# A change to a kernel

A Trainium2 kernel in raw Bass. Each change is traced through the code before it is run; then its result is given, and at the end why.

## The inputs

From the reference program:

~~~python
D_MODEL = 1024
BATCH = 1
SEQ = 256
DEPTH = 2
DEC_BATCH = 8
DEC_SEQ = 1
PAST_LEN = 2048
PAGE_SIZE = 128
N_EVEN = (DEPTH + 1) // 2
N_ODD = DEPTH // 2
ALPHA = (2 * DEPTH) ** 0.25
BETA = (8 * DEPTH) ** -0.25
LN_EPS = 1e-5
MIX_WIDTH = D_MODEL
A_HEADS = 4
A_DK = 128
A_DV = 128
A_WIDTH = A_HEADS * A_DV
A_CHUNK = 64
B_WIDTH = MIX_WIDTH - A_WIDTH
POOL_SIZES = (2, 4, 8, 16)
B_GROUPS = len(POOL_SIZES)
B_GW = B_WIDTH // B_GROUPS
POOL_CTX = max(POOL_SIZES) - 1
IN_A_WIDTH = 2 * A_HEADS * A_DK + 2 * A_WIDTH + B_WIDTH
C_HEADS = 16
C_KV_HEADS = 2
C_GROUP = C_HEADS // C_KV_HEADS
C_HD = 64
WINDOW = 128
C_SCALE = C_HD ** -0.5
IN_C_WIDTH = (C_HEADS + 2 * C_KV_HEADS) * C_HD
N_MEM = 256
M_HEADS = 4
M_HD = D_MODEL // M_HEADS
M_SCALE = M_HD ** -0.5
PEER_HEADS = 8
N_KEYS = 128
N_EXPERTS = N_KEYS * N_KEYS
PEER_DQ = 256
PEER_TOPK = 16
PEER_BLOCK = 128
kernel_name = 'hybrid_hgrn2_pool_swa_peer_step'
F32 = jnp.float32
~~~

The reference program's inputs, by name, type and shape:

~~~text
x_prompt: float32 [1, 256, 1024]
x_sample: float32 [8, 1, 1024]
mem_prompt: float32 [1, 256, 1024]
state_hgrn: float32 [1, 8, 4, 128, 128]
state_pool: float32 [1, 8, 15, 512]
cache_swa_k: float32 [1, 8, 128, 2, 64]
cache_swa_v: float32 [1, 8, 128, 2, 64]
cache_mem_k: float32 [2, 8, 256, 4, 256]
cache_mem_v: float32 [2, 8, 256, 4, 256]
w_in_a: float32 [1, 1024, 2560]
hgrn_gamma: float32 [2, 512]
hgrn_norm_g: float32 [1, 512]
pool_w: float32 [1, 4, 128, 128]
pool_scale: float32 [1, 512]
w_out_a: float32 [1, 1024, 1024]
w_in_c: float32 [1, 1024, 1280]
attn_sinks: float32 [1, 16]
w_out_c: float32 [1, 1024, 1024]
mem_wq: float32 [2, 1024, 1024]
mem_wkv: float32 [2, 1024, 2048]
mem_wo: float32 [2, 1024, 1024]
peer_wq: float32 [2, 1024, 2048]
peer_subkeys: float32 [2, 8, 2, 128, 128]
peer_u: float32 [2, 16384, 1024]
peer_v: float32 [2, 16384, 1024]
ln_g: float32 [2, 3, 1024]
ln_b: float32 [2, 3, 1024]
~~~

## The kernel

This version passes the check below. Parts that the changes do not touch are left out, as marked.

~~~python
from contextlib import ExitStack
import concourse.bass as bass
from concourse import mybir
F32 = mybir.dt.float32
F32R = mybir.dt.float32r
F16 = mybir.dt.float16
U32 = mybir.dt.uint32
ALU = mybir.AluOpType
ACT = mybir.ActivationFunctionType
AX = mybir.AxisListType.X
P = 128
D = 1024
DC = D // P
TP = 256
TS = 8
T = TP + TS
TX = T + 2
LAYERS = 2
ALPHA = float((2 * LAYERS) ** 0.25)
# ... lines 20 to 22 left out
CHUNK = 64
LEVELS = tuple(1 << i for i in range(6))
POOL_SIZES = (2, 4, 8, 16)
CTX = 15
KV = 2
# ... lines 28 to 30 left out
MHD = 256
NMEM = 256
PH = 8
TOPK = 16
NKEYS = 128
LOWEST = -3.0e38
SLOTS = 4
# ... lines 38 to 46 left out
        step = Step(nc, io, top)
# ... lines 48 to 61 left out
class Step:
    def __init__(self, nc, io, top):
        self.nc, self.io = nc, io
        self.sb = lambda name, shape, dt=F32, ctx=top: ctx.enter_context(nc.sbuf_tensor(name, shape, dt))
        self.ring, self.ring_lo = self.pair("slab_ring", [P, SLOTS, D], "slab_ring_lo", [P, SLOTS, DC, P])
        self.x = self.sb("x_T", [P, DC, T])
        self.const = self.sb("constants", [P, C_END])
        self.ln = self.sb("ln_scale_shift", [P, LAYERS * 3, 2, DC])
        self.operand_at = (nc.sbuf_base + 31) // 32 * 32
        self.own, operand_hi = self.pair("sample_own_rows", [P, DC * T], "operand_hi", [P, DC, T])
        self.mixed, operand_lo = self.pair("mixed_T", [P, DC, T], "operand_lo", [P, DC, T])
# ... lines 73 to 78 stand in the diff
        self.product_done = nc.alloc_semaphore("projection_product_done")
        self.slab_hi_ready = nc.alloc_semaphore("projection_slab_hi_ready")
        self.slab_lo_ready = [nc.alloc_semaphore(f"projection_slab_lo{g}_ready") for g in range(2)]
        self.half_product_done = nc.alloc_semaphore("projection_half_product_done")
        self.split_number = {}
        self.mixed_split = (None, None)
        self.u_split = nc.alloc_semaphore("u_half_slab_split")
        self.u_product = nc.alloc_semaphore("u_half_product_done")
        self.v_split = nc.alloc_semaphore("v_half_slab_split")
        self.stored = nc.alloc_semaphore("outputs_stored")
        self.constants_ready = nc.alloc_semaphore("constants_ready")
        self.vector_done = nc.alloc_semaphore("vector_instruction_done")
        self.scalar_done = nc.alloc_semaphore("scalar_instruction_done")
        self.gpsimd_done = nc.alloc_semaphore("gpsimd_instruction_done")
# ... lines 93 to 95 left out
        self.hidden = nc.dram_tensor("decoded_hidden", (P, NKEYS * TS), F32, kind="Internal").ap()
        self.slabs = []
        kinds = {"projection": 0, "u": 0, "v": 0}
        for layer in range(LAYERS):
# ... lines 100 to 106 left out
        self.used = 0
        self.loaded = 0
    def pair(self, name, shape, name_r, shape_r, ctx=None):
        address = (self.nc.sbuf_base + 31) // 32 * 32
        one = self.sb(name, shape, ctx=ctx) if ctx else self.sb(name, shape)
        return one, self.nc.alloc_sbuf_tensor_at(name_r, shape_r, F32R, offset=address)
# ... lines 113 to 124 left out
    def sem(self, name):
        s = self.nc.alloc_semaphore(name)
        self.layer_sems.append(s)
        return s
    def link(self, engine, name, instruction, wait=True):
        sem = {"vector": self.vector_done, "scalar": self.scalar_done, "gpsimd": self.gpsimd_done}[name]
        self.count[name] += 1
        instruction.then_inc(sem, 1)
        if wait:
            engine.wait_ge(sem, self.count[name])
    def store(self, engine, dst, src):
        self.stores += 1
        engine.dma_start(dst, src).then_inc(self.stored, 16)
    def slot_free(self, sp, n):
        if n < SLOTS:
            return
# ... lines 141 to 148 stand in the diff
            self.slot_free(sp, n)
            sp.dma_start(self.ring[:, n % SLOTS, :], src[k]).then_inc(self.slab_ready[n % SLOTS], 16)
        self.loaded = max(self.loaded, min(end, len(self.slabs)))
    def wait_slab(self, engine, n):
        engine.wait_ge(self.slab_ready[n % SLOTS], 16 * (n // SLOTS + 1))
    def slab(self, n):
        return self.ring[:, n % SLOTS, :].rearrange("p (c m) -> p c m", c=DC)
    def product_count(self, n):
        assert self.slabs[n][0] == "projection"
        return self.slabs[n][1] + 1
    def open_attention(self, layer, ctx):
        self.attention_at = (self.nc.sbuf_base + 31) // 32 * 32
        self.q = self.sb(f"query_T{layer}", [P, DC, T], ctx=ctx)
        self.mem_k = self.sb(f"mem_k_T{layer}", [P, DC, NMEM], ctx=ctx)
        self.mem_v = self.sb(f"mem_v{layer}", [P, NMEM // P, D], ctx=ctx)
# ... lines 164 to 172 left out
    def load_values(self, sp, layer, b, part):
        sp.dma_start(self.cache[1][:, b], self.io["cache_v"][layer, b]).then_inc(self.values_loaded[part], 16)
    def store_result(self):
        nc, io = self.nc, self.io
# ... lines 177 to 194 left out
def split_low(step, engine, n, halves):
    nc, k = step.nc, step.split_number[n]
    for g in halves:
        cs = slice(g * HC, (g + 1) * HC)
        engine.wait_ge(step.slab_hi_ready, 2 * k + g + 1)
        (nc.gpsimd if engine is nc.gpsimd else nc.vector).tensor_tensor(
            step.ring_lo[:, n % SLOTS, cs], step.slab(n)[:, cs], step.slab_hi[:, (k + 1) % 2, cs].bitcast(F32),
            ALU.subtract).then_inc(step.slab_lo_ready[g], 1)
def slabs_split(step, pool, n, halves=(0,)):
    for g in halves:
        pool.wait_ge(step.slab_lo_ready[g], step.split_number[n] + 1)
def product(step, pe, n, bank, s_part=None, operand=None, width=T, between=None, s_from=0, s_ahead=None):
    nc, k = step.nc, step.split_number[n]
    xh, xl = operand or step.operand
    wh, wl = step.slab_hi[:, (k + 1) % 2], step.ring_lo[:, n % SLOTS]
# ... lines 210 to 219 left out
        last = nc.tensor.matmul(out, wl[:, c, :], xh[:, c, :], start=False, stop=(c == DC - 1))
# ... lines 221 to 227 left out
class Fold:
    def __init__(self, step, layer, which, count, room, split=0, chunks=0, operand=None, first_bank=3, mixed=(None, None)):
        self.operand, self.first_bank = operand or step.operand, first_bank
        self.mixed_written, self.ahead_split = mixed
        self.step, self.layer, self.which, self.count, self.split, self.chunks = step, layer, which, count, split, chunks
        self.base = step.used
# ... lines 234 to 237 left out
        part = lambda n, k: room[:, n * T:(n + k) * T]
# ... lines 239 to 266 left out
        step, nc = self.step, self.step.nc
# ... lines 268 to 292 left out
    def scalar(self, act, result, scale, after, before_last=None):
        step, nc = self.step, self.step.nc
        hi = step.operand[0]
        if not self.split:
            split_high(step, act, self.base)
        for c in range(self.chunks, DC):
            if self.mixed_written is not None:
                act.wait_ge(self.mixed_written, 2 * c + 2)
            nc.scalar.activation(hi[:, c, :], step.mixed[:, c, :], ACT.Copy).then_inc(self.mixed_hi, 1)
# ... lines 302 to 305 left out
        for j in range(DC):
            split_high(step, act, self.base + j + 2)
            act.wait_ge(self.res, j + 1)
            nc.scalar.activation(step.later[:, 0, j, 0:T], step.x[:, j, :], ACT.Identity,
                                 scale=self.g(j)).then_inc(self.scaled_hi, 1)
# ... lines 311 to 313 left out
        def columns(k):
            act.wait_ge(step.product_done, step.product_count(self.query + k))
            nc.scalar.activation(self.columns[:, k, :], step.ps[:, self.bank(k), T:TX], ACT.Copy,
                                 scale=scale).then_inc(self.cols, 1)
# ... lines 318 to 349 left out
    def vector(self, dve, result, scale, after, ready=None):
        step, nc = self.step, self.step.nc
        hi, lo = step.operand
# ... lines 353 to 412 left out
    def gpsimd(self, pool):
        step, nc = self.step, self.step.nc
        x = step.x
        for j in range(DC + self.count):
            if j >= self.split:
                split_low(step, pool, self.base + j, (0,))
            c = j - 2
            if 1 <= c < DC - 1:
                pool.wait_ge(self.res, c + 1)
                if c >= 2:
                    pool.wait_ge(self.added, c - 1)
                nc.gpsimd.tensor_tensor(self.total, self.total if c >= 2 else x[:, 0, :], x[:, c, :],
                                        ALU.add).then_inc(self.added, 1)
        slabs_split(step, pool, self.query + self.count - 1)
# ... lines 427 to 429 left out
def attention_to_peer_query(step, layer, block):
    nc, io, ps = step.nc, step.io, step.ps
    L = f"_{layer}"
# ... lines 433 to 435 left out
    first = Fold(step, layer, 0, DC, cv[:].rearrange("p b m d -> p (b m d)"), 2, CHUNKS_AHEAD if layer % 2 else 0,
# ... lines 437 to 439 left out
    step.big = at("expert_activations", [P, NKEYS, T], 0)
# ... lines 441 to 445 left out
    hi = at("cross_operand_hi", [P, DC, T], keys_at, F32R)
    lo = step.operand[1]
# ... lines 448 to 452 left out
    scale = MHD ** -0.5
# ... lines 454 to 459 left out
    with ExitStack() as c1:
        room = step.squares[:].rearrange("p c t -> p (c t)")[:, 0:2 * D]
        two = (step.split_number[second.base] + 1) % 2
# ... lines 463 to 531 left out
        s_hi = step.sem("u_hi_ready" + L)
# ... lines 533 to 753 left out
        self.step, self.base, self.mem, self.bank_of = step, base, mem, bank
# ... lines 755 to 774 left out
        step, nc = self.step, self.step.nc
# ... lines 776 to 783 left out
        step, nc = self.step, self.step.nc
# ... lines 785 to 788 left out
def hgrn_pool_mixer(step, layer):
    nc, io, ps = step.nc, step.io, step.ps
    H4 = HEADS_A
    NP, NS = H4 * TP, H4 * TS
    base = step.used
    with ExitStack() as ctx:
# ... lines 795 to 821 left out
        NB = 3
# ... lines 823 to 839 left out
        def difference(dve, i):
            if i >= NB:
                dve.wait_ge(s_pd, 2 + i - NB + 1)
            half = LEVELS[i]
# ... lines 844 to 867 left out
        with ExitStack() as c1, nc.Block("mixer_in", no_gpsimd_drain=True) as block:
# ... lines 869 to 872 left out
            s_cp = step.sem("chunk_copied")
# ... lines 874 to 919 left out
            def _(pe):
                def first_product():
                    wh, wl = step.slab_hi[:, 1], step.ring_lo[:, base % SLOTS]
# ... lines 923 to 1064 left out
        base = step.used
        with ExitStack() as c1, nc.Block("mixer_attention", no_gpsimd_drain=True) as block:
# ... lines 1067 to 1340 left out
            def _(dve):
# ... lines 1342 to 1386 left out
                first = tiles(kd)[:, :, 0, :]
# ... lines 1388 to 1428 left out
CHUNKS_AHEAD = 6
def window_mixer(step, layer, block):
    nc, io, ps = step.nc, step.io, step.ps
    base = step.used
    with ExitStack() as ctx:
# ... lines 1434 to 1447 left out
        PAIRS = TS * KV
# ... lines 1449 to 1453 left out
        with ExitStack():
            s_cp = step.sem("window_chunk_copied")
# ... lines 1456 to 1501 left out
        base = step.used
        with ExitStack() as c1:
# ... lines 1504 to 1533 left out
            s_xc = step.sem("window_mixed_chunk_hi_ready")
# ... lines 1535 to 1781 left out
def peer(step, layer, block, query):
    nc, io, ps = step.nc, step.io, step.ps
    L = f"_{layer}"
    with ExitStack() as ctx:
        step.sb("room_of_expert_activations" + L, [P, NKEYS, T], ctx=ctx)
        big = step.big
# ... lines 1788 to 1799 left out
        over, step.layer_sems = step.layer_sems, []
# ... lines 1801 to 1812 left out
def peer_up(step, layer, block, big, qT, scratch, query_part, row_index, row_gate, ahead):
    nc, io, ps = step.nc, step.io, step.ps
    L = f"_{layer}"
    base = step.used
    ub = step.slabs[base][1]
    query, keys_ready, s_xl, s_hi, first_hi = query_part
# ... lines 1819 to 1829 left out
    NB = 3
    GBANKS = 5
    iota = ps[:, 7, 0:P]
    with ExitStack() as c1:
        step.sb("room_of_u_hi" + L, [P, 4, HC, P], ctx=c1)
        hi, first_v_lo = ahead[2:4]
# ... lines 1836 to 1863 left out
        s_wh = step.sem("first_w_hi_ready" + L)
        wh, wl = ahead[0:2]
# ... lines 1866 to 1880 left out
        def _(pool):
            def split(i, s, first=False):
                for g in range(2):
                    pool.wait_ge(s_hi, 2 * (SLOTS * i + s) + g + 1)
                    buf = (2 * s + g) % 4
                    part = first_hi if first and s < 2 else hi
# ... lines 1887 to 1896 left out
        def _(pe):
# ... lines 1898 to 1918 left out
            def up(i, s, first):
# ... lines 1920 to 1924 left out
                part = first_hi if first and s < 2 else hi
                bank = ps[:, s % 2, 0:T]
                for g in range(2):
                    pe.wait_ge(step.u_split, 2 * (ub + SLOTS * i + s) + g + 1)
                    buf = (2 * s + g) % 4
# ... lines 1930 to 1977 left out
        def _(act):
            def high(i, s, g):
                if g == 0:
                    act.wait_ge(step.slab_ready[s], ready(i))
                act.wait_ge(step.u_product, half_done(SLOTS * i + s - 2, g))
                buf = (2 * s + g) % 4
                nc.scalar.activation(hi[:, buf], step.slab(s)[:, g * HC:(g + 1) * HC, :], ACT.Copy).then_inc(s_hi, 1)
# ... lines 1985 to 2024 left out
            for n in range(PLAIN, NKEYS):
# ... lines 2026 to 2037 left out
                if n == NKEYS - 2:
                    act.wait_ge(s_ga, GROUPS)
                    nc.scalar.activation(wh[:], big[:, 0, 0:TP], ACT.Copy).then_inc(s_wh, 1)
                    step.wait_slab(act, base + NKEYS)
                    for g in range(2):
                        nc.scalar.activation(hi[:, g], step.slab(v_slot)[:, chunks_of(g), :], ACT.Copy).then_inc(s_vh, 1)
        @block.vector
        def _(dve):
            link = lambda ins, wait=True: step.link(dve, "vector", ins, wait)
            rest = take(2 * PH * P).rearrange("p (k n) -> p k n", n=P)
# ... lines 2048 to 2053 left out
            part = take(PH * TOPK, U32).rearrange("p (h n) -> p h n", h=PH)
            partf = take(PH * TOPK).rearrange("p (h n) -> p h n", h=PH)
            cand2 = rest.rearrange("p k n -> p (k n)").rearrange("p (h n) -> p h n", h=PH)
            def route(t, heads, score, chosen):
# ... lines 2058 to 2107 left out
                nc.vector.tensor_copy(partf[:, 0, 0:1], part[:, 0, 0:1]).then_inc(s_rt, 1)
# ... lines 2109 to 2117 left out
            for t, (w, heads) in enumerate(((pick[:, 0, 2, :], PH), (pick[:, 1, 2, :], PH), (pick_s[:, 2, :], 1))):
# ... lines 2119 to 2123 left out
                nc.vector.tensor_tensor(w, w, d.unsqueeze(2).to_broadcast([P, heads, TOPK]), ALU.mult).then_inc(s_w, 1)
# ... lines 2125 to 2174 left out
            for n in range(PLAIN, NKEYS):
                gated = GROUP * groups_before(n)
                if gated:
                    dve.wait_ge(s_g, n + 1)
                    nc.vector.tensor_tensor(big[:, n, 0:gated], gelu_part[:, (n - FIRST_GATED) % 2, 0:gated],
                                            big[:, n, 0:gated], ALU.mult).then_inc(s_wm, 1)
# ... lines 2181 to 2186 left out
                if n == NKEYS - 2:
                    dve.wait_ge(s_wh, 1)
                    nc.vector.tensor_tensor(wl[:], big[:, 0, 0:TP], wh[:].bitcast(F32), ALU.subtract)
                    for g in range(2):
                        dve.wait_ge(s_vh, g + 1)
                        nc.vector.tensor_tensor(first_v_lo[:, chunks_of(g), :], step.slab(v_slot)[:, chunks_of(g), :],
                                                hi[:, g].bitcast(F32), ALU.subtract).then_inc(step.v_split, 1)
    step.used += NKEYS
# ... lines 2195 to 2206 stand in the diff
    room = step.squares[:].rearrange("p c t -> p (c t)")
    dense = room[:, 0:NKEYS * TS]
    own = room[:, 1536:1536 + NG * 32].rearrange("p (j n) -> p j n", n=32)
# ... lines 2210 to 2213 left out
                       room[:, 2062 + 20 * t:2063 + 20 * t], room[:, 2063 + 20 * t:2064 + 20 * t])
    flat = big[:].rearrange("p n t -> p (n t)")
    z = [flat[:, 0:D], flat[:, D:2 * D], flat[0:TS, 2 * D:3 * D]]
# ... lines 2217 to 2223 stand in the diff
        w_at = (nc.sbuf_base + 31) // 32 * 32
        wh = step.sb("w_hi" + L, [P, 2, TP], F32R, ctx=c1)
        wl = step.sb("w_lo" + L, [P, 2, TP], F32R, ctx=c1)
        v_at = step.operand_at + (w_at - step.operand_at) % SAME_PLACE
# ... lines 2228 to 2234 stand in the diff
        s_dense = step.sem("decoded_hidden_copied" + L)
        s_out = step.sem("decoded_hidden_stored" + L)
        s_hid = step.sem("decoded_hidden_gathered" + L)
# ... lines 2238 to 2244 left out
        s_ys = step.sem("decoded_output_ready" + L)
        s_xt = step.sem("x_tokens_transposed" + L)
        s_xc = step.sem("x_tokens_copied" + L)
        s_std = step.sem("decoded_deviation_ready" + L)
        s_var = step.sem("decoded_variance_ready" + L)
        def token_round(r):
            t, g = r // 2, r % 2
            a, b = TOKEN_TILES[t]
# ... lines 2253 to 2270 stand in the diff
        @block.gpsimd
        def _(pool):
            pool.wait_ge(step.v_split, 2 * vb + 2)
# ... lines 2274 to 2280 left out
            pool.wait_ge(step.u_product, 2 * (step.slabs[base - 1][1] + 1))
            fetch(1)
            fetch(3)
            pool.wait_ge(s_y, 2)
# ... lines 2285 to 2288 left out
                nc.gpsimd.indirect_dma_start(hidden[:, j:j + 1], None, hidden_of,
                                             bass.IndirectOffsetOnAxis(row_index[:, 1, j:j + 1], 0)).then_inc(s_hid, 16)
            pool.wait_ge(s_val, 1)
# ... lines 2292 to 2312 stand in the diff
                    nc.scalar.activation(dense.rearrange("p (n t) -> p n t", t=TS), big[:, :, TP:T],
                                         ACT.Copy).then_inc(s_dense, 1)
                if n == SUM_FROM:
                    act.wait_ge(s_val, NG // NB)
                    for g in range(2):
                        nc.scalar.activation(got[:, 0, g * HALF:(g + 1) * HALF], ps[:, 6 + g, :], ACT.Copy).then_inc(s_part, 1)
                for r in range(6):
                    if n == TOKENS_AT[r] + 1:
# ... lines 2321 to 2350 stand in the diff
                                         axis=AX).then_inc(s_tab, 1)
                if n == OWN_AT:
                    dve.wait_ge(s_hid, 16 * NG)
# ... lines 2354 to 2357 left out
                    nc.vector.tensor_tensor(own[:, :, 0:TS], hidden.unsqueeze(2).to_broadcast([P, NG, TS]),
                                            token_of.unsqueeze(1).to_broadcast([P, NG, TS]), ALU.mult).then_inc(s_own, 1)
                if n == SUM_FROM + 5:
                    dve.wait_ge(s_xc, 6)
                    dve.wait_ge(s_ys, 1)
                    link = lambda ins: step.link(dve, "vector", ins)
# ... lines 2364 to 2392 stand in the diff
                        v_hi, v_lo, w_hi, w_lo = first_hi[:, half], first_lo[:, half], ahead[0][:], ahead[1][:]
                    else:
                        v_hi, v_lo, w_hi, w_lo = hi[:, buf, :], lo[:, buf, :], wh[:, b, :], wl[:, b, :]
                    for t in range(2):
# ... lines 2397 to 2404 stand in the diff
                    for q in range(NB):
                        if g == 0:
                            pe.wait_ge(s_got[q], 16 * (m + 1))
                        last = nc.tensor.matmul(ps[32 * q:32 * q + 32, 6 + g, :], own[:, NB * m + q, :],
                                                got[:, q, g * HALF:(g + 1) * HALF], start=(m == 0), stop=(m == NG // NB - 1))
                last.then_inc(s_val, 1)
            def add_groups():
                pe.wait_ge(s_part, 2)
                for g in range(2):
                    last = nc.tensor.matmul(ps[0:TS, (4, 6)[g], :], group_of, got[:, 0, g * HALF:(g + 1) * HALF],
                                            start=True, stop=True)
                last.then_inc(s_ys, 1)
            def token_transposes(r):
                t, g, a, b = token_round(r)
                if r:
                    pe.wait_ge(s_xc, r)
# ... lines 2421 to 2448 stand in the diff
                        last = nc.tensor.matmul(bank, wh[:, b, ts], lo[:, buf, :], start=False, stop=(n == NKEYS - 1))
                        if n == NKEYS - 1:
                            last.then_inc(norm.tile_done, 1)
            norm.tensor(pe)
    step.used += NKEYS
KEEP_BUSY = 14
TOKEN_TILES = ((0, P), (P, TP), (TP, T))
class TokenNorm:
    FIRST_BANK = 4
    def __init__(self, step, layer, z, small, next_slab):
        self.step, self.layer, self.z, self.small, self.next_slab = step, layer, z, small, next_slab
        self.sub = layer * 3 + 2
        HALF = D // 2
        self.halves = [slice(g * HALF, (g + 1) * HALF) for g in range(2)]
        L = f"_{layer}"
# ... lines 2464 to 2467 left out
        self.sums = step.sem("residual_half_ready" + L)
# ... lines 2469 to 2487 left out
        step = self.step
# ... lines 2489 to 2493 left out
    def vector(self, dve):
        step, nc, z = self.step, self.step.nc, self.z
        xh, xl = step.operand
        link = lambda ins: step.link(dve, "vector", ins)
        def residual(t):
# ... lines 2499 to 2506 stand in the diff
                dve.wait_ge(self.sums, 2 * t + g + 1)
                last = nc.vector.bn_stats(stats[:, 6 * g:6 * g + 6], z[t][:, self.halves[g]])
            link(last)
# ... lines 2510 to 2522 left out
        nc.vector.tensor_scalar(z[1][:, self.halves[0]], z[1][:, self.halves[0]], mv[:, 0:1], std, ALU.subtract,
                                ALU.mult).then_inc(self.normed_v, 1)
        def low(c):
            dve.wait_ge(self.hi_a, c + 1)
            nc.vector.tensor_tensor(xl[:, 2 * c + 1, :], step.x[:, 2 * c + 1, :], xh[:, 2 * c + 1, :].bitcast(F32),
                                    ALU.subtract).then_inc(self.lo_v, 1)
        for c in range(DC // 2):
            j = 2 * c + 1
            dve.wait_ge(self.turned, j + 1)
            nc.vector.tensor_scalar(step.x[:, j, :], self.bank(j), self.g(j), self.b(j), ALU.mult, ALU.add).then_inc(self.xv, 1)
# ... lines 2533 to 2539 left out
    def tensor(self, pe):
        step, nc, z = self.step, self.step.nc, self.z
# ... lines 2542 to 2556 left out
        pe.wait_ge(self.sums, 4)
# ... lines 2558 to 2569 left out
        wh, wl = step.slab_hi[:, (k + 1) % 2], step.ring_lo[:, n % SLOTS]
# ... lines 2571 to 2582 left out
    def scalar(self, act):
        step, nc, z = self.step, self.step.nc, self.z
# ... lines 2585 to 2589 left out
        def normed(t, halves):
            stats, mv, std, shift = self.small(t)
            act.wait_ge(self.shift, t + 1)
            for g in halves:
                half = z[t][:, self.halves[g]]
                nc.scalar.activation(half, half, ACT.Identity, scale=std, bias=shift).then_inc(self.normed_a, 1)
# ... lines 2596 to 2603 left out
        for c in range(DC // 2):
            j = 2 * c
            act.wait_ge(self.turned, j + 1)
            nc.scalar.activation(step.x[:, j, :], self.bank(j), ACT.Identity, scale=self.g(j), bias=self.b(j)).then_inc(self.xa, 1)
            if self.next_slab is not None:
                act.wait_ge(self.xv, c + 1)
                nc.scalar.activation(xh[:, j + 1, :], step.x[:, j + 1, :], ACT.Copy).then_inc(self.hi_a, 1)
    def gpsimd(self, pool):
        step, nc = self.step, self.step.nc
        xh, xl = step.operand
        if self.next_slab is None:
            return
        split_low(step, pool, self.next_slab, (0, 1))
        split_low(step, pool, self.next_slab + 1, (0, 1))
        for c in range(DC // 2):
            pool.wait_ge(self.hi_v, c + 1)
            nc.gpsimd.tensor_tensor(xl[:, 2 * c, :], step.x[:, 2 * c, :], xh[:, 2 * c, :].bitcast(F32),
                                    ALU.subtract).then_inc(self.lo_p, 1)
        pool.wait_ge(self.lo_p, DC // 2)
_PROJ_COUNTS = (20 + 16 + 8 + 8 + 8 + 16, 12 + 16 + 8 + 8 + 8 + 16)
_OUTS = {
# ... lines 2625 to 2629 left out
    "mem_k_out": (LAYERS, P, DC, NMEM), "mem_v_out": (LAYERS, P, NMEM // P, D),
# ... lines 2631 to 2653 left out
def kernel(**inputs):
# ... lines 2655 to 2660 left out
    def slabs(w):
# ... lines 2662 to 2677 left out
    part = [w[:, i * 512:(i + 1) * 512] for i in (0, 1, 3, 2, 4)]
    first = (part, [wc[:, :nq]] + dup)
    outs = (a["w_out_a"][0], a["w_out_c"][0])
    cols = []
    for layer in range(LAYERS):
# ... lines 2683 to 2700 left out
    io = {k: nc.dram_tensor(f"in_{k}", v.shape, F32, kind="ExternalInput").ap() for k, v in arrays.items()}
    for k, shape in _OUTS.items():
        io[k] = nc.dram_tensor(f"out_{k}", shape, F32, kind="ExternalOutput").ap()
# ... lines 2704 to 2721 left out
~~~

## The check

Each version is built for the chip and then run in the instruction-level simulator with its race detector on. The run must end, and the outputs must be finite and agree with the reference within bounds. A version can fail by a data race, a semaphore race, a deadlock, NaN or inf, wrong values, a read of memory that it has not written, or a refusal by the build. The simulator fills memory that was never written with NaN and refuses most reads of bytes that still belong to an earlier tile. The race detector takes semaphore waits and drains, with what follows from them, as order. Queue order serves between TensorE's matmuls and transposes, except in the row-tile case below; on another engine it does not order a compute instruction's write after an earlier compute instruction's read, whatever the distance. It also counts as data races, when nothing orders them, two engines on one PSUM bank and 32-partition quadrant, reads included; two matmuls from different row tiles of one tiling mode into one bank and quadrant; and two Pool instructions in which different Q7 cores both read or both write the same 16 partitions, the cores being counted from each operand's start partition. A wait on an engine's compute instruction covers its earlier compute instructions. Most reads of SBUF or PSUM bytes last written under another tensor's name are refused, padding included.

## Change 1, to the kernel above

~~~diff
--- before.py
+++ after.py
@@ -73,6 +73,7 @@
         self.operand = (operand_hi, operand_lo)
         self.operand_end = nc.sbuf_base
         self.later = None
+        self.squares_at = (nc.sbuf_base + 31) // 32 * 32
         self.squares, self.slab_hi = self.pair("squares", [P, DC, T], "slab_hi", [P, 2, DC, P])
         self.ps = top.enter_context(nc.psum_tensor("banks", [P, 8, 512], F32))
         self.slab_ready = [nc.alloc_semaphore(f"slab_ready{s}") for s in range(SLOTS)]
@@ -141,8 +142,10 @@
         kind, k = self.slabs[n - SLOTS][:2]
         if kind == "projection":
             sp.wait_ge(self.product_done, k + 1)
+        elif kind == "u":
+            sp.wait_ge(self.u_product, 2 * (k + 1))
         else:
-            sp.wait_ge(self.u_product if kind == "u" else self.v_split, 2 * (k + 1))
+            sp.wait_ge(self.v_split, 2 * (k // NKEYS * SINGLES + single(k % NKEYS) + 1))
     def load_until(self, sp, end):
         for n in range(self.loaded, min(end, len(self.slabs))):
             _, _, src, k = self.slabs[n]
@@ -2195,12 +2198,30 @@
     return s_g, s_wm
 FIRST_GATED = next(n for n in range(NKEYS) if groups_before(n))
 SAME_PLACE = 512
-OWN_AT, VALUES_AT, SUM_FROM, UNROLLED = 10, (12, 18), 22, 32
+OWN_AT, VALUES_AT, SUM_FROM = 10, (12, 18), 22
+DECODED_STD_AT, DECODED_NORM_AT = 30, 31
+PAIRS_FROM, PAIRS_END = 32, 124
+PAIRS = (PAIRS_END - PAIRS_FROM) // SLOTS
+SINGLES = NKEYS - 2 * PAIRS
+def in_pair(n):
+    return PAIRS_FROM <= n < PAIRS_END and n % SLOTS < 2
+def single(n):
+    assert not in_pair(n)
+    if n < PAIRS_FROM:
+        return n
+    if n >= PAIRS_END:
+        return n - 2 * PAIRS
+    return n - 2 * ((n - PAIRS_FROM) // SLOTS + 1)
+ACT_OF = {"a11": 0, "a12": 1, "a22": 2, "s3": 3, "s1": 4, "s2": 5, "s4": 6}
+VAL_OF = {"t1": 0, "t3": 1, "t2": 2, "t4": 3, "b11": 4, "b21": 5, "b22": 6}
+PAIR_PRODUCTS = (("a11", "b11", 4), ("a12", "b21", 0), ("s4", "b22", 1), ("s1", "t1", 5), ("s3", "t3", 7), ("s2", "t2", 6),
+                 ("a22", "t4", 2))
+PER_PAIR = len(PAIR_PRODUCTS)
 def peer_down(step, layer, block, big, row_index, row_gate, ahead, s_read, s_gated, over):
     nc, io, ps = step.nc, step.io, step.ps
     L = f"_{layer}"
     base = step.used
-    vb = step.slabs[base][1]
+    vb = layer * SINGLES
     HALF = D // 2
     NG = TOPK // 2
     NB = 4
@@ -2217,7 +2238,9 @@
     FREED = -(-3 * D // T)
     TOKENS_AT = (13, 16, 19, 21, 23, 25)
     norm = TokenNorm(step, layer, z, small, base + NKEYS if layer + 1 < LAYERS else None)
+    big_at = step.attention_at
     with ExitStack() as c1:
+        got_at = (nc.sbuf_base + 31) // 32 * 32
         got = step.sb("gathered_rows" + L, [P, NB, D], ctx=c1)
         first_hi = ahead[2][:, 0:2].rearrange("p b c m -> p (b c m)")
         first_lo = ahead[3][:].rearrange("p c m -> p (c m)")
@@ -2228,7 +2251,31 @@
         assert v_at + 2 * 4 * HALF * 4 <= step.operand_end
         hi, lo = (nc.alloc_sbuf_tensor_at(f"v_{name}" + L, [P, 4, HALF], F32R, offset=v_at + k * 4 * HALF * 4)
                   for k, name in enumerate(("hi", "lo")))
+        parts_at = step.squares_at
+        wp = nc.alloc_sbuf_tensor_at("pair_w_parts" + L, [P, 2, PER_PAIR, P], F32R, offset=parts_at)
+        ws = nc.alloc_sbuf_tensor_at("pair_w_sums" + L, [P, PER_PAIR, P], F32, offset=parts_at + PER_PAIR * P * 4)
+        low_at = got_at + (parts_at - got_at) % SAME_PLACE
+        assert low_at + PER_PAIR * HALF * 4 <= got_at + NB * D * 4
+        pair_lo = nc.alloc_sbuf_tensor_at("pair_v_lo" + L, [P, PER_PAIR, HALF], F32R, offset=low_at)
+        pair_sum = nc.alloc_sbuf_tensor_at("pair_v_sums" + L, [P, PER_PAIR, HALF], F32, offset=low_at)
+        high_at = big_at + 3 * D * 4
+        high_at += (parts_at - high_at) % SAME_PLACE
+        pair_hi = nc.alloc_sbuf_tensor_at("pair_v_hi" + L, [P, PER_PAIR, HALF], F32R, offset=high_at)
+        PASSED = -(-(high_at + PER_PAIR * HALF * 4 - big_at) // (4 * T))
         s_hi = step.sem("v_hi_ready" + L)
+        s_t13 = nc.alloc_semaphore("pair_value_sums_of_two_ready" + L)
+        s_t24 = nc.alloc_semaphore("pair_value_sums_of_more_ready" + L)
+        s_ws = nc.alloc_semaphore("pair_w_sums_ready" + L)
+        s_s2 = nc.alloc_semaphore("pair_w_sum_of_three_ready" + L)
+        s_pvh = nc.alloc_semaphore("pair_v_hi_ready" + L)
+        s_pvl = nc.alloc_semaphore("pair_v_lo_ready" + L)
+        s_pwh = nc.alloc_semaphore("pair_w_hi_ready" + L)
+        s_pwl = nc.alloc_semaphore("pair_w_lo_ready" + L)
+        s_q = nc.alloc_semaphore("pair_product_ready" + L)
+        s_q1c = nc.alloc_semaphore("pair_first_sum_copied" + L)
+        s_cv = nc.alloc_semaphore("pair_sums_added_vector" + L)
+        s_cp = nc.alloc_semaphore("pair_sums_added_gpsimd" + L)
+        pair_sems = [s_t13, s_t24, s_ws, s_s2, s_pvh, s_pvl, s_pwh, s_pwl, s_q, s_q1c, s_cv, s_cp]
         s_wh = step.sem("w_hi_ready" + L)
         s_wl = step.sem("w_lo_ready" + L)
         s_y = step.sem("down_half_product_ready" + L)
@@ -2253,18 +2300,21 @@
             return t, g, a, b
         @block.sync
         def _(sp):
-            def refill(i, s):
-                sp.wait_ge(step.v_split, 2 * (vb + SLOTS * i + s + 1 - SLOTS))
-                sp.dma_start(step.ring[:, s, :], io["v"][layer * P + SLOTS * i + s]).then_inc(step.slab_ready[s], 16)
-            for s in range(2):
-                refill(1, s)
+            def refill(n):
+                before = n - SLOTS
+                if in_pair(before):
+                    pair = (before - PAIRS_FROM) // SLOTS
+                    sp.wait_ge(s_pvl, 4 * pair + 2)
+                    sp.wait_ge(s_t24, 2 * pair + 1 + before % 2)
+                else:
+                    sp.wait_ge(step.v_split, 2 * (vb + single(before) + 1))
+                sp.dma_start(step.ring[:, n % SLOTS, :], io["v"][layer * P + n]).then_inc(step.slab_ready[n % SLOTS], 16)
+            for n in range(SLOTS, SLOTS + 2):
+                refill(n)
             sp.wait_ge(s_dense, 1)
             sp.dma_start(step.hidden, dense).then_inc(s_out, 16)
-            for s in range(2, SLOTS):
-                refill(1, s)
-            with sp.Fori(2, NKEYS // SLOTS) as i:
-                for s in range(SLOTS):
-                    refill(i, s)
+            for n in range(SLOTS + 2, NKEYS):
+                refill(n)
             step.loaded = base + NKEYS
             step.load_until(sp, base + NKEYS + SLOTS)
             norm.sync(sp)
@@ -2292,21 +2342,78 @@
             nc.clear_and_free_semaphores(over)
             for j in range(NB, NG):
                 fetch(j)
+            def sums_of_more(pair):
+                pool.wait_ge(s_t13, pair + 1)
+                if pair:
+                    pool.wait_ge(s_q, PER_PAIR * (pair - 1) + 6)
+                nc.gpsimd.tensor_tensor(pair_sum[:, 2, :], pair_sum[:, 1, :], step.ring[:, 0, 0:HALF], ALU.add).then_inc(s_t24, 1)
+                pool.wait_ge(s_t24, 2 * pair + 1)
+                if pair:
+                    pool.wait_ge(s_q, PER_PAIR * pair)
+                nc.gpsimd.tensor_tensor(pair_sum[:, 3, :], pair_sum[:, 2, :], step.ring[:, 1, 0:HALF], ALU.add).then_inc(s_t24, 1)
+            def low(n):
+                k = single(n)
+                for g in range(2):
+                    pool.wait_ge(s_hi, 2 * k + g - 1)
+                    buf = (2 * k + g) % 4
+                    nc.gpsimd.tensor_tensor(lo[:, buf, :], step.ring[:, n % SLOTS, g * HALF:(g + 1) * HALF],
+                                            hi[:, buf, :].bitcast(F32), ALU.subtract).then_inc(step.v_split, 1)
+            pool.wait_ge(s_ys, 1)
+            for pair in range(PAIRS):
+                sums_of_more(pair)
+                if pair == 0:
+                    pool.wait_ge(step.v_split, 2 * (vb + single(PAIRS_FROM - 1) + 1))
+                for s in range(2, SLOTS):
+                    low(PAIRS_FROM + SLOTS * pair + s)
+            pool.wait_ge(s_cv, 2)
+            nc.gpsimd.tensor_tensor(z[1][:, 0:HALF], z[1][:, 0:HALF], pair_sum[:, 0, :], ALU.subtract).then_inc(s_cp, 1)
+            pool.wait_ge(s_cv, 3)
+            for t in range(2):
+                nc.gpsimd.tensor_tensor(z[t][:, HALF:D], z[t][:, HALF:D], pair_sum[:, 1, :], ALU.add).then_inc(s_cp, 1)
+            pool.wait_ge(s_cp, 3)
             norm.gpsimd(pool)
+            if layer + 1 < LAYERS:
+                nc.clear_and_free_semaphores(pair_sems)
         @block.scalar
         def _(act):
-            def high(i, s, first):
-                n = SLOTS * i + s
-                act.wait_ge(step.slab_ready[s], 16 * (base // SLOTS + 1) + 16 * i)
+            def high(n):
+                s, k = n % SLOTS, single(n)
+                step.wait_slab(act, base + n)
                 for g in range(2):
-                    if not (first and s < 2):
-                        act.wait_ge(s_y, 2 * n + g - 3)
+                    if k >= 2:
+                        act.wait_ge(s_y, 2 * k + g - 3)
                     if g:
-                        nc.scalar.activation(wh[:, s % 2, :], big[:, n, 0:TP], ACT.Copy).then_inc(s_wh, 1)
-                    nc.scalar.activation(hi[:, (2 * s + g) % 4, :], step.ring[:, s, g * HALF:(g + 1) * HALF],
+                        nc.scalar.activation(wh[:, k % 2, :], big[:, n, 0:TP], ACT.Copy).then_inc(s_wh, 1)
+                    nc.scalar.activation(hi[:, (2 * k + g) % 4, :], step.ring[:, s, g * HALF:(g + 1) * HALF],
                                          ACT.Copy).then_inc(s_hi, 1)
-            for n in range(1, UNROLLED):
-                high(n // SLOTS, n % SLOTS, n < SLOTS)
+            def used(pair, k):
+                if pair:
+                    act.wait_ge(s_q, PER_PAIR * (pair - 1) + k)
+            def pair_high(pair):
+                n = PAIRS_FROM + SLOTS * pair
+                step.wait_slab(act, base + n)
+                used(pair, 1)
+                nc.scalar.activation(pair_hi[:, 4, :], step.ring[:, 0, 0:HALF], ACT.Copy).then_inc(s_pvh, 1)
+                step.wait_slab(act, base + n + 1)
+                used(pair, 3)
+                nc.scalar.activation(pair_hi[:, 5:7, :].rearrange("p b f -> p (b f)"), step.ring[:, 1, :],
+                                     ACT.Copy).then_inc(s_pvh, 1)
+                nc.scalar.activation(wp[:, 0, 0, :], big[:, n, 0:P], ACT.Copy).then_inc(s_pwh, 1)
+                used(pair, PER_PAIR)
+                nc.scalar.activation(wp[:, 0, 1:3, :].rearrange("p b f -> p (b f)"), big[:, n + 1, 0:TP],
+                                     ACT.Copy).then_inc(s_pwh, 1)
+                act.wait_ge(s_t13, pair + 1)
+                nc.scalar.activation(pair_hi[:, 0:2, :].rearrange("p b f -> p (b f)"),
+                                     pair_sum[:, 0:2, :].rearrange("p b f -> p (b f)"), ACT.Copy).then_inc(s_pvh, 1)
+                act.wait_ge(s_ws, pair + 1)
+                nc.scalar.activation(wp[:, 0, 3:PER_PAIR, :].rearrange("p b f -> p (b f)"),
+                                     ws[:, 3:PER_PAIR, :].rearrange("p b f -> p (b f)"), ACT.Copy).then_inc(s_pwh, 1)
+            def pair_high_last(pair):
+                act.wait_ge(s_t24, 2 * pair + 2)
+                nc.scalar.activation(pair_hi[:, 2:4, :].rearrange("p b f -> p (b f)"),
+                                     pair_sum[:, 2:4, :].rearrange("p b f -> p (b f)"), ACT.Copy).then_inc(s_pvh, 1)
+            for n in range(1, PAIRS_FROM):
+                high(n)
                 if n == 1:
                     act.wait_ge(s_gated, NKEYS - FIRST_GATED)
                     act.wait_ge(s_read, NKEYS)
@@ -2321,30 +2428,81 @@
                         t, g, a, b = token_round(r)
                         act.wait_ge(s_xt, r + 1)
                         act.wait_ge(s_wl, FREED - 1)
-                        nc.scalar.activation(z[t][:, g * HALF:(g + 1) * HALF], ps[0:b - a, 5, :], ACT.Copy).then_inc(s_xc, 1)
-                if n == UNROLLED - 2:
+                        nc.scalar.activation(z[t][:, g * HALF:(g + 1) * HALF], ps[0:b - a, 5, :], ACT.Copy,
+                                             scale=ALPHA).then_inc(s_xc, 1)
+                if n == DECODED_STD_AT:
                     act.wait_ge(s_var, 1)
                     stats, mv, std, shift = small(2)
                     nc.scalar.activation(std[0:TS], mv[0:TS, 1:2], ACT.Sqrt, bias=step.eps[0:TS]).then_inc(s_std, 1)
-            with act.Fori(UNROLLED // SLOTS, NKEYS // SLOTS) as i:
-                for s in range(SLOTS):
-                    high(i, s, False)
+            act.wait_ge(s_ys, 1)
+            act.wait_ge(s_wl, PASSED)
+            for pair in range(PAIRS):
+                n = PAIRS_FROM + SLOTS * pair
+                pair_high(pair)
+                high(n + 2)
+                pair_high_last(pair)
+                high(n + 3)
+            act.wait_ge(s_q, PER_PAIR * PAIRS)
+            nc.scalar.activation(pair_sum[:, 2, :], ps[:, 4, :], ACT.Copy).then_inc(s_q1c, 1)
+            for n in range(PAIRS_END, NKEYS):
+                high(n)
             norm.scalar(act)
         @block.vector
         def _(dve):
-            def low(i, s):
-                n = SLOTS * i + s
+            def w_low(n):
+                k = single(n)
+                dve.wait_ge(s_wh, k)
+                nc.vector.tensor_tensor(wl[:, k % 2, :], big[:, n, 0:TP], wh[:, k % 2, :].bitcast(F32),
+                                        ALU.subtract).then_inc(s_wl, 1)
+            def low(n):
+                k = single(n)
                 for g in range(2):
                     if g:
-                        dve.wait_ge(s_wh, n)
-                        nc.vector.tensor_tensor(wl[:, s % 2, :], big[:, n, 0:TP], wh[:, s % 2, :].bitcast(F32),
-                                                ALU.subtract).then_inc(s_wl, 1)
-                    dve.wait_ge(s_hi, 2 * n + g - 1)
-                    buf = (2 * s + g) % 4
-                    nc.vector.tensor_tensor(lo[:, buf, :], step.ring[:, s, g * HALF:(g + 1) * HALF],
+                        w_low(n)
+                    dve.wait_ge(s_hi, 2 * k + g - 1)
+                    buf = (2 * k + g) % 4
+                    nc.vector.tensor_tensor(lo[:, buf, :], step.ring[:, n % SLOTS, g * HALF:(g + 1) * HALF],
                                             hi[:, buf, :].bitcast(F32), ALU.subtract).then_inc(step.v_split, 1)
-            for n in range(1, UNROLLED):
-                low(n // SLOTS, n % SLOTS)
+            def used(pair, k):
+                if pair:
+                    dve.wait_ge(s_q, PER_PAIR * (pair - 1) + k)
+            def pair_v_low(pair, k, blocks, source):
+                dve.wait_ge(s_pvh, 4 * pair + k + 1)
+                flat_of = lambda part: part[:, blocks, :].rearrange("p b f -> p (b f)")
+                nc.vector.tensor_tensor(flat_of(pair_lo), source, flat_of(pair_hi).bitcast(F32), ALU.subtract).then_inc(s_pvl, 1)
+            def pair_w_low(pair, k, blocks, source):
+                dve.wait_ge(s_pwh, 3 * pair + k + 1)
+                flat_of = lambda part: part[:, blocks, :].rearrange("p b f -> p (b f)")
+                nc.vector.tensor_tensor(flat_of(wp[:, 1]), source, flat_of(wp[:, 0]).bitcast(F32), ALU.subtract).then_inc(s_pwl, 1)
+            def pair_low(pair):
+                n = PAIRS_FROM + SLOTS * pair
+                two = slice(0, 2)
+                sums = lambda blocks: pair_sum[:, blocks, :].rearrange("p b f -> p (b f)")
+                pair_v_low(pair, 0, slice(4, 5), step.ring[:, 0, 0:HALF])
+                step.wait_slab(dve, base + n + 1)
+                used(pair, 5)
+                halves = step.ring[:, 0:2, :].rearrange("p s (g f) -> p (s g) f", g=2)
+                nc.vector.tensor_tensor(pair_sum[:, two, :], halves[:, 0:4:3, :],
+                                        halves[:, 1:2, :].to_broadcast([P, 2, HALF]), ALU.add).then_inc(s_t13, 1)
+                pair_v_low(pair, 1, slice(5, 7), step.ring[:, 1, :])
+                used(pair, 6)
+                a11, a21, a12, a22 = (big[:, n + s, t * P:(t + 1) * P] for s in range(2) for t in range(2))
+                nc.vector.tensor_tensor(ws[:, 3, :], a11, a21, ALU.subtract)
+                nc.vector.tensor_tensor(ws[:, 4, :], a22, a21, ALU.subtract).then_inc(s_s2, 1)
+                dve.wait_ge(s_s2, 2 * pair + 1)
+                nc.vector.tensor_tensor(ws[:, 5, :], a11, ws[:, 4, :], ALU.add).then_inc(s_s2, 1)
+                dve.wait_ge(s_s2, 2 * pair + 2)
+                nc.vector.tensor_tensor(ws[:, 6, :], a12, ws[:, 5, :], ALU.subtract).then_inc(s_ws, 1)
+                pair_w_low(pair, 0, slice(0, 1), big[:, n, 0:P])
+                pair_w_low(pair, 1, slice(1, 3), big[:, n + 1, 0:TP])
+                dve.wait_ge(s_t24, 2 * pair + 1)
+                pair_v_low(pair, 2, slice(0, 2), sums(slice(0, 2)))
+                pair_w_low(pair, 2, slice(3, PER_PAIR), ws[:, 3:PER_PAIR, :].rearrange("p b f -> p (b f)"))
+                w_low(n + 2)
+                pair_v_low(pair, 3, slice(2, 4), sums(slice(2, 4)))
+                w_low(n + 3)
+            for n in range(1, PAIRS_FROM):
+                low(n)
                 if n == 1:
                     nc.vector.reduce_sum(token_of, step.ident.rearrange("p (b t) -> p t b", t=TS), axis=AX)
                     nc.vector.reduce_sum(group_of, step.ident.rearrange("p (b t) -> p t b", t=32)[:, 0:TS, :],
@@ -2364,29 +2522,45 @@
                     stats, mv, std, shift = (part[0:TS] for part in small(2))
                     for g in range(2):
                         half = z[2][:, g * HALF:(g + 1) * HALF]
-                        link(nc.vector.scalar_tensor_tensor(out=half, in0=half, scalar=ALPHA, in1=ps[0:TS, (4, 6)[g], :],
-                                                            op0=ALU.mult, op1=ALU.add))
+                        link(nc.vector.tensor_tensor(half, half, ps[0:TS, (4, 6)[g], :], ALU.add))
                         last = nc.vector.bn_stats(stats[:, 6 * g:6 * g + 6], half)
                     link(last)
                     nc.vector.bn_aggr(mv, stats).then_inc(s_var, 1)
-                if n == UNROLLED - 1:
+                if n == DECODED_NORM_AT:
                     dve.wait_ge(s_std, 1)
                     link(nc.vector.reciprocal(std, std))
                     nc.vector.tensor_scalar(z[2], z[2], mv[:, 0:1], std, ALU.subtract, ALU.mult).then_inc(norm.decoded, 1)
-            with dve.Fori(UNROLLED // SLOTS, NKEYS // SLOTS) as i:
-                for s in range(SLOTS):
-                    low(i, s)
+            for pair in range(PAIRS):
+                pair_low(pair)
+            q1, q5, q6, q7 = (ps[:, k, :] for k in range(4, 8))
+            spread, rest = pair_sum[:, 0, :], pair_sum[:, 1, :]
+            add = lambda out, a, b, op, sem: nc.vector.tensor_tensor(out, a, b, op).then_inc(sem, 1)
+            dve.wait_ge(s_q1c, 1)
+            add(z[0][:, 0:HALF], z[0][:, 0:HALF], q1, ALU.add, s_cv)
+            add(spread, q6, pair_sum[:, 2, :], ALU.subtract, s_cv)
+            dve.wait_ge(s_cv, 2)
+            add(rest, spread, q5, ALU.subtract, s_cv)
+            dve.wait_ge(step.v_split, 2 * (vb + single(PAIRS_END - 1) + 1))
+            low(PAIRS_END)
+            dve.wait_ge(s_cp, 1)
+            add(z[1][:, 0:HALF], z[1][:, 0:HALF], q7, ALU.add, s_cv)
+            low(PAIRS_END + 1)
+            dve.wait_ge(s_cp, 3)
+            add(z[1][:, HALF:D], z[1][:, HALF:D], q7, ALU.subtract, s_cv)
+            for n in range(PAIRS_END + 2, NKEYS):
+                low(n)
+            dve.wait_ge(s_cv, 5)
             norm.vector(dve)
         @block.tensor
         def _(pe):
-            def down(i, s, first, final):
-                n = SLOTS * i + s
-                b = s % 2
+            def down(n):
+                k, first = single(n), n == 0
+                b = k % 2
                 if not first:
-                    pe.wait_ge(s_wl, n)
+                    pe.wait_ge(s_wl, k)
                 for g in range(2):
-                    pe.wait_ge(step.v_split, 2 * (vb + n) + g + 1)
-                    buf = (2 * s + g) % 4
+                    pe.wait_ge(step.v_split, 2 * (vb + k) + g + 1)
+                    buf = (2 * k + g) % 4
                     if first:
                         pe.wait_ge(s_read, NKEYS - 1 + g)
                         half = slice(g * HALF, (g + 1) * HALF)
@@ -2397,8 +2571,19 @@
                         bank, ts = ps[:, 2 * t + g, :], slice(t * P, (t + 1) * P)
                         nc.tensor.matmul(bank, w_hi[:, ts], v_hi, start=first, stop=False)
                         nc.tensor.matmul(bank, w_lo[:, ts], v_hi, start=False, stop=False)
-                        last = nc.tensor.matmul(bank, w_hi[:, ts], v_lo, start=False, stop=final)
+                        last = nc.tensor.matmul(bank, w_hi[:, ts], v_lo, start=False, stop=False)
                     last.then_inc(s_y, 1)
+            def down_pair(pair):
+                w_parts_of = {"a11": 1, "a12": 2, "a22": 2, "s1": 3, "s2": 3, "s3": 3, "s4": 3}
+                v_parts_of = {"b11": 1, "b21": 2, "b22": 2, "t1": 3, "t3": 3, "t2": 4, "t4": 4}
+                for w, v, k in PAIR_PRODUCTS:
+                    pe.wait_ge(s_pwl, 3 * pair + w_parts_of[w])
+                    pe.wait_ge(s_pvl, 4 * pair + v_parts_of[v])
+                    bank, a, b = ps[:, k, :], ACT_OF[w], VAL_OF[v]
+                    nc.tensor.matmul(bank, wp[:, 0, a, :], pair_hi[:, b, :], start=(k >= 4 and pair == 0), stop=False)
+                    nc.tensor.matmul(bank, wp[:, 1, a, :], pair_hi[:, b, :], start=False, stop=False)
+                    nc.tensor.matmul(bank, wp[:, 0, a, :], pair_lo[:, b, :], start=False,
+                                     stop=(k >= 4 and pair == PAIRS - 1)).then_inc(s_q, 1)
             def values(m):
                 pe.wait_ge(s_own, 1)
                 for g in range(2):
@@ -2421,28 +2606,31 @@
                 for k in range(HC):
                     last = nc.tensor.transpose(ps[0:b - a, 5, k * P:(k + 1) * P], step.x[:, g * HC + k, a:b], step.ident)
                 last.then_inc(s_xt, 1)
-            for n in range(UNROLLED):
-                down(n // SLOTS, n % SLOTS, n == 0, False)
+            for n in range(PAIRS_FROM):
+                down(n)
                 if n in VALUES_AT:
                     values(VALUES_AT.index(n))
                 if n == SUM_FROM + 1:
                     add_groups()
                 if n in TOKENS_AT:
                     token_transposes(TOKENS_AT.index(n))
-            with pe.Fori(UNROLLED // SLOTS, NKEYS // SLOTS - 1) as i:
-                for s in range(SLOTS):
-                    down(i, s, False, False)
-            for s in range(SLOTS - 2):
-                down(NKEYS // SLOTS - 1, s, False, False)
+            pe.wait_ge(s_var, 1)
+            for pair in range(PAIRS):
+                down_pair(pair)
+                for s in range(2, SLOTS):
+                    down(PAIRS_FROM + SLOTS * pair + s)
+            for n in range(PAIRS_END, NKEYS - 2):
+                down(n)
             for t in range(2):
                 for n in (NKEYS - 2, NKEYS - 1):
-                    b = n % 2
+                    k = single(n)
+                    b = k % 2
                     if t == 0:
-                        pe.wait_ge(s_wl, n)
+                        pe.wait_ge(s_wl, k)
                     for g in range(2):
                         if t == 0:
-                            pe.wait_ge(step.v_split, 2 * (vb + n) + g + 1)
-                        buf = (2 * n + g) % 4
+                            pe.wait_ge(step.v_split, 2 * (vb + k) + g + 1)
+                        buf = (2 * k + g) % 4
                         bank, ts = ps[:, 2 * t + g, :], slice(t * P, (t + 1) * P)
                         nc.tensor.matmul(bank, wh[:, b, ts], hi[:, buf, :], start=False, stop=False)
                         nc.tensor.matmul(bank, wl[:, b, ts], hi[:, buf, :], start=False, stop=False)
@@ -2499,8 +2687,7 @@
             for g in range(2):
                 dve.wait_ge(self.tile_done, 2 * t + g + 1)
                 half = z[t][:, self.halves[g]]
-                nc.vector.scalar_tensor_tensor(out=half, in0=half, scalar=ALPHA, in1=step.ps[:, 2 * t + g, :], op0=ALU.mult,
-                                               op1=ALU.add).then_inc(self.sums, 1)
+                nc.vector.tensor_tensor(half, half, step.ps[:, 2 * t + g, :], ALU.add).then_inc(self.sums, 1)
         def moments(t):
             stats, mv, std, shift = self.small(t)
             for g in range(2):
~~~

### Trace

1. Hunks in order.
- `squares_at` records the squares/slab_hi address.
- `slot_free` maps v slabs to `SINGLES` counts.
- Constants give `PAIRS` = 92/4 = 23 and `SINGLES` = 128-46 = 82, plus product tables for banks 4,0,1,5,7,6,2.
- `vb = layer * SINGLES`.
- New aliases: `wp`/`ws` over squares, `pair_lo`/`pair_sum` over `got`, `pair_hi` over `big`. Twelve semaphores are added.
- SP refills are unrolled with pair waits.
- Pool gains t2/t4, the `low` of singles inside pairs, the final z sums and a clear.
- ACT gains `pair_high`, and z is copied with `scale=ALPHA`.
- DVE gains `pair_low` and the final combination.
- PE gains `down_pair`, and the final two slabs are indexed by k.
- The residual becomes a plain add.

2. Is the algebra right? With token half t and slab s, the generator yields a11,a21,a12,a22 for (s,t)=(0,0),(0,1),(1,0),(1,1). The sums are s3=a11-a21, s1=a22-a21, s2=a11+s1, s4=a12-s2. `halves[:, 0:4:3]` is b11,b22 and b12 is added, so t1=b11+b12, t3=b22+b12, t2=t3+b11, t4=t2+b21.
- C11 = a12b21 + q1.
- C12: s4b22 + (q6-q1-q5) leaves a11b12+a12b22.
- C21: a22t4 - (q6-q1) + q7 leaves a21b11+a22b21.
- C22: rest - q7 leaves a21b12+a22b22.

The final adds have exactly these signs. ALPHA moves from both residual lines into the ACT copy, for z[2] as well, since r runs to 5.

3. Indices: `single(31)`=31, `single(34)`=32, `single(35)`=33, `single(38)`=34, `single(123)`=77, `single(124)`=78, `single(127)`=81. The k values are dense. `s_hi` count 2k+g-1 starts at 1 for n=1. The buffer reuse wait `2 * k + g - 3` equals the end of (k-2,g). v_split passes from DVE to Pool after n=31 (Pool's wait with `single(PAIRS_FROM - 1) + 1`) and back after n=123 (DVE's with `PAIRS_END - 1`). Layer 1 starts at 82*2, as `vb` says.

4. Space aliases. `wp` takes 2*7*128*4 = 7168 bytes of 8448; `ws` starts at 3584 and coincides with `wp[:, 1]`. `small` starts at float 2048, past both. Dense ends at 4096 bytes and own spans 6144-7168. ACT writes `wp` only after `s_ys`, which follows add_groups, values, `s_own` and `s_hid`. The wait between hidden's store and its gather stands in left-out lines. DVE waits `s_ys` at n=27. `pair_lo` needs 14336+511 bytes at most of got's 16384. `pair_hi` ends between 26624 and 27135 bytes, so `PASSED` is 26 and row 26 begins at 27456. `s_wl` ≥ 26 implies DVE saw `s_wh` 26, so the ACT and DVE reads of rows 0-25 are over. z ends at 12288 bytes, below it.

5. Could an in-place low part destroy a sum someone still needs? `pair_v_low(pair, 2...)` overwrites t1,t3. Pool's t2 reads t3, and `dve.wait_ge(s_t24, 2 * pair + 1)` precedes; ACT's copy is waited by `s_pvh` 4p+3. t2,t4 are overwritten after `s_pvh` 4p+4, which follows `s_t24` 2p+2. For ws, ACT copies before `s_pwh` 3p+3. ws[5] and ws[6] read their predecessors after `s_s2` 2p+1 and 2p+2; ws[3] is covered by the later instruction's increment.

6. Reuse by the next pair, with product order a11,a12,s4,s1,s3,s2,a22. hi[4] (b11) waits 1, hi[5:7] waits 3, sums t1,t3 wait 5, ws waits 6, t2 waits 6, t4 waits 7, and wp[0,1:3] (a22) waits 7. wp[0,0] waits 3, which exceeds 1. wp[0,3:7] waits `s_ws`, itself after 6. hi[0:2] waits `s_t13`, after 5. hi[2:4] waits `s_t24`, after 7. Each is at least the last use.

7. PE counts: `s_pwl` parts a11=1, a12/a22=2, sums=3; `s_pvl` b11=1, b21/b22=2, t1/t3=3, t2/t4=4. These equal DVE's issue order.

8. Ring: slot 0 is refilled after `s_pvl` 4p+2 (which covers t13) and `s_t24` 2p+1; slot 1 after 2p+2. The ACT reads come before the DVE lows through `s_pvh`. The last such waits are for n=124,125 with p=22: 90 and 45, 46. They are met.

9. Does a pair cycle? ACT `high(n+2)` waits, besides its slab, only for k-2, a single of the previous pair. For pair 0 those are n=30,31. DVE places `w_low(n+2)` before the last value part; ACT supplies `s_wh` in `high(n+2)` and then `pair_high_last`. Pool's t2,t4 need only t13 and the previous pair's products. PE's pair then has everything, and `down(n+2)` follows. For pair 22, ACT waits `s_q` 161 only after issuing `high(123)`. There is no cycle.

10. PSUM. Pair 0 starts banks 4,5,6,7 with start=True after `pe.wait_ge(s_var, 1)`. DVE's reads of 4 and 6 and, through `s_xc` 6 and `s_ys`, ACT's reads of 5,6,7 are before it. Banks 0,1,2 keep accumulating with start=False. At the end ACT reads bank 4 after 161 and DVE after `s_q1c`, so they never share it. PE meanwhile writes only banks 0-3.

11. Could `norm.tensor`, which uses banks from 4, overwrite q7 early? PE's last `v_split` wait concerns n=127, which DVE issues after both q7 adds. A wait on that covers the earlier DVE instructions, whatever stands in the omitted opening lines.

12. Final sums: Pool subtracts spread after `s_cv` 2, adds rest after 3; DVE adds q7 after `s_cp` 1 and subtracts after 3. `dve.wait_ge(s_cv, 5)` precedes the residual. Each DVE add has one PSUM input, and Pool touches SBUF only. As the Trainium skill's PSUM page demands, no Pool operand lies in PSUM.

13. Clear: every count has been waited for (t24 46, pvl 92, pwl 69, q 161, cv 5, cp 3). PE, DVE, ACT and SP waits precede `hi_v` through turned and `slab_ready`. Can freed numbers be incremented by layer 1 before the clear? The clear follows `lo_p` 4, and PE could start the next product from `lo_p` alone. That matters only if an early layer-1 semaphore takes one of these twelve; the earlier-freed `over` set is also available, and the allocation order is not printed. This remains the open risk.

14. Weighing: arithmetic, counts, aliases and banks all close. The riskiest new access is the in-place `pair_lo` over `pair_sum`, closed by `dve.wait_ge(s_t24, 2 * pair + 1)` and the `s_pvh` waits. The remaining doubt is semaphore reuse after the late clear, possible and not shown. The forecast is a pass.

Verdict before the run: it passes the check (chance of passing: 71 in 100).

### Result

The version failed with a semaphore race.

~~~text
SemaphoreRace: Activation (I-15916) increments semaphore 158:window_chunk_copied from 0 to 1 but is not ordered after Pool (I-11485), which cleared it: on hardware the increment may land before that and be discarded.
~~~

## Trying a fix

Step 13 left this open. Pool I-11485 is `nc.clear_and_free_semaphores(pair_sems)`, after every `lo_p` increment; number 158 returns as `window_chunk_copied`, and Activation I-15916 is ordered only after those. The clear must follow `hi_v` 1 and precede `lo_p` 1.

~~~diff
--- before.py
+++ after.py
@@ -2372,7 +2372,5 @@
                 nc.gpsimd.tensor_tensor(z[t][:, HALF:D], z[t][:, HALF:D], pair_sum[:, 1, :], ALU.add).then_inc(s_cp, 1)
             pool.wait_ge(s_cp, 3)
-            norm.gpsimd(pool)
-            if layer + 1 < LAYERS:
-                nc.clear_and_free_semaphores(pair_sems)
+            norm.gpsimd(pool, pair_sems)
         @block.scalar
         def _(act):
@@ -2796,5 +2794,5 @@
                 act.wait_ge(self.xv, c + 1)
                 nc.scalar.activation(xh[:, j + 1, :], step.x[:, j + 1, :], ACT.Copy).then_inc(self.hi_a, 1)
-    def gpsimd(self, pool):
+    def gpsimd(self, pool, spent):
         step, nc = self.step, self.step.nc
         xh, xl = step.operand
@@ -2805,4 +2803,6 @@
         for c in range(DC // 2):
             pool.wait_ge(self.hi_v, c + 1)
+            if c == 0:
+                nc.clear_and_free_semaphores(spent)
             nc.gpsimd.tensor_tensor(xl[:, 2 * c, :], step.x[:, 2 * c, :], xh[:, 2 * c, :].bitcast(F32),
                                     ALU.subtract).then_inc(self.lo_p, 1)
~~~

`hi_v` 1 follows the first complete transposed chunk, hence all uses of the pair semaphores, so the clear is safe there. All four `lo_p` increments now follow it, and the next product likely waits for them before Activation copies its result. No semaphore or wait is added. The remaining risk is a layer 1 increment on another freed number that does not depend on `lo_p`; the left-out lines hide that. A pass is more likely than not. Chance of passing: 72 in 100.

The patched version passed the check.

The run confirms that clearing inside the `lo_p` loop removes the race; the patched version was not run on a chip. It cures the fault and keeps the whole change; Pool's four subtractions now stand behind the clear. "must follow `hi_v` 1" is too strict: `sums` 1, raised after `dve.wait_ge(s_cv, 5)` and the first finished half of a tile, already follows the pair semaphores' uses. To "precede `lo_p` 1" is likewise one sufficient place: the rule in the message asks that an increment on the reused number be ordered after the clear, not that the clear stand before this one signal. That Activation waits through `lo_p` rested on left-out lines, rightly marked likely in the forecast.

## Why change 1 failed

The rule, from the message: an increment on a reused number must be ordered after the clear, or it may be discarded. A wait placed before the clear orders the clear after old work and orders nobody after the clear.

Before the change these twelve semaphores did not exist, and the clear of `over` stands earlier in the Pool block, ahead of `norm.gpsimd(pool)` and its signals. That the racing clear was the pair semaphores' own follows from the repair, which moves only that clear and passes.

The Trainium skill's architecture page says engines run in parallel and synchronize only through semaphores, so a late clear could erase a count and leave its waiter stuck. The code holds nothing against it, however wide the usual time gap.

The trace in hindsight. Step 13 stood at the place. It asked whether freed numbers could be incremented before the clear, and rightly saw that "PE could start the next product from `lo_p` alone". It then left the risk open because "the allocation order is not printed", and step 14 called it "possible and not shown".

The allocator's choice did not have to be known to see the fault's shape: `clear_and_free_semaphores` releases twelve numbers exactly when `layer + 1 < LAYERS`, layer 1 allocates through `step.sem`, and no increment follows the clear in that Pool block. A number handed back with no order behind its clear is unsafe for its next owner. The step checked that old waits precede the clear, and left the other side open.

The mention of the `over` set as an alternative source did not close anything either. That set is cleared earlier in the Pool block, before the printed `s_cp` and `lo_p` increments. The recounted numbers hold: 46, 92, 69, 161 and 5; also 82 singles, 23 pairs and `PASSED` = 26.

To carry over. When a change clears and frees semaphores for a later layer to reuse, check both sides: every old wait and increment precedes the clear, and the clear precedes a signal that the new owners' first increments depend on. A clear placed after the last of its engine's signals that another engine's increment on the reused number depends on fails the second.
